# A change to a kernel

A Trainium2 kernel in raw Bass. Each change is traced through the code before it is run; then its result is given, and at the end why.

## The inputs

From the reference program:

~~~python
D_MODEL = 1024
BATCH = 1
SEQ = 256
DEPTH = 2
GRID_W = 64
CTX_LEN = 256
N_HEADS = 8
N_KV_HEADS = 2
HEAD_DIM = 64
GROUP = N_HEADS // N_KV_HEADS
ATTN_W = N_HEADS * HEAD_DIM
KV_W = N_KV_HEADS * HEAD_DIM
CONV_W = D_MODEL // 2
CONV_K = 3
WINDOW = 128
BLOCK = 128
D_FF = 2816
ROPE_THETA = 10000.0
EPS = 1e-6
N_MOD = 9
NEG_INF = -1e30
PROJ_SIZES = (ATTN_W, KV_W, KV_W, CONV_W, CONV_W, CONV_W, D_MODEL, D_MODEL)
PROJ_W = ATTN_W + 2 * KV_W + 3 * CONV_W + 2 * D_MODEL
kernel_name = 'hybrid_dit_gqa_sink_shortconv_macaron'
_drawn_inputs = setup_inputs
def setup_inputs(seed: int = 0) -> dict:
    key = jax.random.key(seed)
    ks = jax.random.split(key, 20)
    def nrm(k, shape, scale):
        return jax.random.normal(k, shape, jnp.float32) * scale
    return {
        'x': nrm(ks[0], (BATCH, SEQ, D_MODEL), 1.0),
        'c': nrm(ks[1], (BATCH, D_MODEL), 1.0),
        'ctx': nrm(ks[2], (BATCH, CTX_LEN, D_MODEL), 1.0),
        'c_ctx': nrm(ks[3], (D_MODEL,), 1.0),
        'w_ada': nrm(ks[4], (DEPTH, D_MODEL, N_MOD * D_MODEL), 0.5 * D_MODEL ** -0.5),
        'b_ada': nrm(ks[5], (DEPTH, N_MOD * D_MODEL), 0.02),
        'norm_w': 1.0 + nrm(ks[6], (DEPTH, 3, D_MODEL), 0.02),
        'ffn1_wi': nrm(ks[7], (DEPTH, D_MODEL, 2 * D_FF), D_MODEL ** -0.5),
        'ffn1_wo': nrm(ks[8], (DEPTH, D_FF, D_MODEL), D_FF ** -0.5),
        'w_in': nrm(ks[9], (DEPTH, D_MODEL, PROJ_W), D_MODEL ** -0.5),
        'conv_w': nrm(ks[10], (DEPTH, CONV_K, CONV_W), CONV_K ** -0.5),
        'sink': nrm(ks[11], (DEPTH, N_HEADS), 0.5),
        'w_oa': nrm(ks[12], (DEPTH, ATTN_W, D_MODEL), ATTN_W ** -0.5),
        'w_ob': nrm(ks[13], (DEPTH, CONV_W, D_MODEL), CONV_W ** -0.5),
        'w_out': nrm(ks[14], (DEPTH, D_MODEL, D_MODEL), D_MODEL ** -0.5),
        'ffn2_wi': nrm(ks[15], (DEPTH, D_MODEL, 2 * D_FF), D_MODEL ** -0.5),
        'ffn2_wo': nrm(ks[16], (DEPTH, D_FF, D_MODEL), D_FF ** -0.5),
        'final_norm_w': 1.0 + nrm(ks[17], (D_MODEL,), 0.02),
    }
def setup_inputs(seed=0):
    import zlib
    import numpy as np
    out = dict(_drawn_inputs(seed))
    spreads = {}
    factors = {'ctx': 3.357, 'norm_w': 4.582, 'sink': 8.0, 'final_norm_w': 2.88}
    for name, (base, spread) in spreads.items():
        noise = np.random.default_rng([zlib.crc32(name.encode()), seed]).standard_normal(out[name].shape)
        drawn = base * np.exp(spread * noise) if base else spread * noise
        out[name] = __import__('jax').numpy.asarray(drawn.astype(out[name].dtype))
    for name, factor in factors.items():
        out[name] = (out[name] * factor).astype(out[name].dtype)
    return out
~~~

## The kernel

This version passes the check below. Parts that the changes do not touch are left out, as marked.

~~~python
from contextlib import ExitStack
import numpy as np
import concourse.bass as bass
from concourse import mybir
P = 128
F32 = mybir.dt.float32
F32R = mybir.dt.float32r
ALU = mybir.AluOpType
ACT = mybir.ActivationFunctionType
AX_X = mybir.AxisListType.X
D = 1024
DC = D // P
SEQ = 256
CTX = 256
TOK = SEQ + CTX
DEPTH = 2
NMOD = 9
# ... lines 18 to 23 left out
DFF = 2816
FC = DFF // P
GROUPS = FC // 2
# ... lines 27 to 36 left out
RING = 4
PIECE = 8 * P
V_NORM, V_CONV, V_FIN, V_C = 0, 48, 72, 80
V_BADA = 96
NVEC = V_BADA + DEPTH * NMOD * DC
# ... lines 42 to 57 left out
SHORT_AT = 112
def span(t):
    at = SHORT_AT if t == SEQ else 0
    return slice(at, at + t)
WI_P, WO_P, OA_P, OB_P, OUT_P = 4 * GROUPS, FC, CC, CC, DC
UNITS = ["kv", "q0", "q1", "c0", "u0", "b0", "c1", "u1", "b1"] + [f"g{i}" for i in range(8)]
PROJ_P = 2 * len(UNITS)
ACT_UNITS = [u for u, k in enumerate(UNITS) if k[0] in "qkcg"]
DVE_UNITS = [u for u, k in enumerate(UNITS) if k[0] in "ub"]
def piece_plan():
    first, n, ways = {}, 0, []
    for l in range(DEPTH):
        for name, count in (("wi1", WI_P), ("wo1", WO_P), ("proj", PROJ_P), ("oa", OA_P), ("ob", OB_P),
                            ("out", OUT_P), ("wi2", WI_P), ("wo2", WO_P)):
            first[name, l] = n
            ways += [4 if name == "proj" and 2 <= j < 6 else 2 if name == "oa" else 1 for j in range(count)]
            n += count
    at, loaded = [0] * RING, []
    for j, w in enumerate(ways):
        at[j % RING] += 16 * w
# ... lines 78 to 84 stand in the diff
    return (m + 4) % 8
def build(nc, x, c, ctx, c_ctx, w_ada, b_ada, norm_w, ffn1_wi, ffn1_wo, w_in, conv_w, sink, w_oa, w_ob, w_out,
          ffn2_wi, ffn2_wo, final_norm_w, consts, out):
    stack = ExitStack()
    with stack:
        def sb(name, shape, dt=F32):
            return stack.enter_context(nc.sbuf_tensor(name, shape, dt))
# ... lines 92 to 99 stand in the diff
        T = sb("T", [P, 4, TOK])
        cst = sb("cst", [P, N_CONST])
        VT = sb("VT", [P, NVEC])
        mod = sb("mod", [P, DEPTH * NMOD, DC, 2])
        normA = sb("normA", [P, DC, 2])
        gateH = sb("gateH", [P, DC, 2])
        cact = sb("cact", [P, 2, DC])
        sinkP = sb("sinkP", [P, DEPTH * HEADS])
        sinkN = sb("sinkN", [P, DEPTH * HEADS])
# ... lines 109 to 125 stand in the diff
            with ExitStack() as s:
                def mb(name, shape, dt=F32):
                    return s.enter_context(nc.sbuf_tensor(name, shape, dt))
                QH = mb("QH", [P, 4, TOK], F32R)
                QL = mb("QL", [P, 4, TOK], F32R)
                KH = mb("KH", [P, TOK], F32R)
                KL = mb("KL", [P, TOK], F32R)
                V32 = mb("V32", [P, TOK])
                VH = mb("VH", [P, 4, P], F32R)
                VL = mb("VL", [P, 4, P], F32R)
# ... lines 136 to 140 left out
                with ExitStack() as s2:
                    GB = s2.enter_context(nc.sbuf_tensor("GB", [P, DC, TOK], F32))
# ... lines 143 to 146 left out
            with ExitStack() as s:
                xin = s.enter_context(nc.sbuf_tensor("xin", [P, 4, D], F32))
                vin = s.enter_context(nc.sbuf_tensor("vin", [P, 3, P], F32))
                ada0a = s.enter_context(nc.sbuf_tensor("ada0a", [P, 4, D], F32))
                s.enter_context(nc.sbuf_tensor("around_rows", [P, 9, P], F32))
                ada0b = s.enter_context(nc.sbuf_tensor("ada0b", [P, 8, D], F32))
            with ExitStack() as s:
                yout = s.enter_context(nc.sbuf_tensor("yout", [P, 2, D], F32))
        ps = [stack.enter_context(nc.psum_tensor(f"ps{i}", [P, TOK], F32)) for i in range(8)]
# ... lines 156 to 162 stand in the diff
        lo_done = sem("lo_done")
        w_used = sem("w_used")
        in_vec, in_x, in_c, in_sink = sem("in_vec"), sem("in_x"), sem("in_c"), sem("in_sink")
        ada0_loaded = [sem(f"ada0_loaded{i}") for i in range(4)]
        ada_loaded = [sem(f"ada_loaded{i}") for i in range(4)]
        ada_used = sem("ada_used")
        bank5_zero = sem("bank5_zero")
# ... lines 170 to 175 stand in the diff
        x_ready = sem("x_ready")
        sq_done = sem("sq_done")
        sq_four = sem("sq_four")
        sq_pair = sem("sq_pair")
        mean_mm = sem("mean_mm")
        rms = sem("rms")
        rms_diag = sem("rms_diag")
        rms_row = sem("rms_row")
        hp_done = sem("hp_done")
        h_hi, h_lo = sem("h_hi"), sem("h_lo")
        a_out, g_silu = sem("a_out"), sem("g_silu")
        g_prod, g_hi, g_lo = sem("g_prod"), sem("g_hi"), sem("g_lo")
        acc_mm = sem("acc_mm")
        oa_out, ob_out, ob_sum = sem("oa_out"), sem("ob_out"), sem("ob_sum")
        m_hi, m_lo = sem("m_hi"), sem("m_lo")
        proj_act, proj_dve = sem("proj_act"), sem("proj_dve")
        rope_mm, rope_done, q_hi, q_lo = sem("rope_mm"), sem("rope_done"), sem("q_hi"), sem("q_lo")
        v_T, v_hi, v_lo = sem("v_T"), sem("v_hi"), sem("v_lo")
        y_hi, y_lo = sem("y_hi"), sem("y_lo")
        s_mm, s_max, p_exp, p_norm = sem("s_mm"), sem("s_max"), sem("p_exp"), sem("p_norm")
        pt_mm, pt_hi, pt_lo = sem("pt_mm"), sem("pt_hi"), sem("pt_lo")
        pv_mm, o_hi, o_lo = sem("pv_mm"), sem("o_hi"), sem("o_lo")
        vec_step = sem("vec_step")
        fin_ready, fin_T, fin_out, stored = sem("fin_ready"), sem("fin_T"), sem("fin_out"), sem("stored")
        def wait(eng, s, v):
            if not isinstance(v, int) or v > 0:
                eng.wait_ge(s, v)
        T_AFTER = [TOK, TOK, TOK, TOK, TOK, SEQ, SEQ]
        T_NORM = [TOK, TOK, TOK, TOK, TOK, SEQ, SEQ]
        def halves(t):
            return t // SEQ
        def x_count(r, m):
            n = sum(DC * (1 if q == 0 else halves(T_AFTER[q])) for q in range(r))
            return n + (m + 1) * (1 if r == 0 else halves(T_AFTER[r]))
        def h_count(v, m):
            return sum(DC * halves(T_NORM[q]) for q in range(v)) + (m + 1) * halves(T_NORM[v])
        def h_span(v, hf):
            at = hf * SEQ + (SHORT_AT if T_NORM[v] == SEQ else 0)
# ... lines 214 to 230 left out
        def _(sp):
# ... lines 232 to 266 left out
            def ffn_loads(l, name, wi, wo):
                n0 = FIRST["wi" + name, l]
                def group(i, half):
                    for j in range(2 * half, 2 * half + 2):
                        load_columns(n0, j, wi, half, i * (2 * P) + (j % 2) * DFF, i)
# ... lines 272 to 285 left out
            for l in range(DEPTH):
# ... lines 287 to 289 left out
                for u, kind in enumerate(UNITS[:9]):
                    i = int(kind[1]) if kind != "kv" else 0
                    for kh in range(2):
                        if kind[0] == "q":
                            n = n0 + 2 * u + kh
                            slot_free(n, 0)
                            dst = raw[:, n % RING, :].rearrange("p (k b r d) -> p k b r d", k=4, b=2, r=2)
                            for b in range(2):
                                for r in range(2):
                                    col = Q0 + (2 * i + b + 4 * r) * HD
                                    sp.dma_start(dst[:, :, b, r, :], wv[:, 4 * kh:4 * kh + 4, col:col + HD]
                                                 ).then_inc(loaded[n % RING], 16)
# ... lines 302 to 307 left out
                for b in range(4):
                    n = FIRST["oa", l] + b
                    slot_free(n, 0)
                    for r in range(2):
                        sp.dma_start(raw[r * HD:(r + 1) * HD, n % RING, :],
                                     w_oa[l, (b + 4 * r) * HD:(b + 4 * r + 1) * HD, :]).then_inc(loaded[n % RING], 16)
                for k in range(4):
                    load_rows(FIRST["ob", l], k, w_ob[l], k)
                for k in range(DC):
                    load_rows(FIRST["out", l], k, w_out[l], k)
                ffn_loads(l, "2", ffn2_wi[l], ffn2_wo[l])
            for tb in range(2):
                sp.wait_ge(fin_out, 2 * tb + 2)
                sp.dma_start(out[0, tb * P:(tb + 1) * P, :], yout[:, tb, :]).then_inc(stored, 16)
# ... lines 322 to 337 stand in the diff
                    if i < 2:
                        pool.wait_ge(sq_done, DC * v + k + 1)
                    else:
                        pool.wait_ge(sq_four, 3 * v + 2)
# ... lines 342 to 361 stand in the diff
            mm = nc.tensor.matmul
            def triple(dst, wa, wb, ra, rb, start, stop, group_check=True):
                kw = {} if group_check else {"skip_group_check": True}
# ... lines 365 to 399 stand in the diff
                pe.wait_ge(lo_done, i * 4 + (n0 + j + 1))
                for k in range(4):
                    if k == 2 and midway is not None:
                        midway()
                    kk = 4 * kh + k
                    ws = [slice(k * 2 * P + b * P, k * 2 * P + (b + 1) * P) for b in range(2)]
                    if v is not None:
                        pe.wait_ge(h_hi, h_count(v, kk))
                        for b, w in enumerate(ws):
                            mm(ps[banks + b][:, 0:t], wH[:, s, w], hH[:, kk, cs], start=(kk == 0), stop=False,
                               skip_group_check=True)
                            mm(ps[banks + b][:, 0:t], wL[:, s, w], hH[:, kk, cs], start=False, stop=False,
                               skip_group_check=True)
                        pe.wait_ge(h_lo, h_count(v, kk))
                        for b, w in enumerate(ws):
                            last = mm(ps[banks + b][:, 0:t], wH[:, s, w], hL[:, kk, cs], start=False,
                                      stop=(kk == DC - 1), skip_group_check=True)
                        continue
                    for b, w in enumerate(ws):
                        last = triple(ps[banks + b][:, 0:t], wH[:, s, w], wL[:, s, w], hH[:, kk, cs], hL[:, kk, cs],
                                      kk == 0, kk == DC - 1, False)
                last.then_inc(w_used, 1)
            def rows_piece(n0, j, k, ra, rb, t, start, stop, i=0, bank_wait=None):
                s = (n0 + j) % RING
                pe.wait_ge(lo_done, i * 4 + (n0 + j + 1))
                for m in range(DC):
                    if bank_wait is not None:
                        bank_wait(m)
                    last = triple(ps[bank_of(m)][:, 0:t], wH[:, s, m * P:(m + 1) * P], wL[:, s, m * P:(m + 1) * P],
# ... lines 429 to 433 left out
                last.then_inc(w_used, 1)
            def last_rows(n0, k, ra, rb, t):
                pe.wait_ge(lo_done, n0 + k + 2)
                for m in range(DC):
                    for kk in (k, k + 1):
                        s = (n0 + kk) % RING
                        ws = slice(m * P, (m + 1) * P)
                        last = triple(ps[bank_of(m)][:, 0:t], wH[:, s, ws], wL[:, s, ws], ra[:, kk, span(t)], rb[:, kk, span(t)],
                                      False, kk == k + 1, False)
                    if m < DC - 1:
                        last.then_inc(acc_mm, 1)
                last.then_inc(w_used, 2)
            def keep_busy(n):
                for _ in range(n):
                    mm(ps[7][:, 0:P], ident, cst[:, 0:P], start=True, stop=True, skip_group_check=True)
            def mean_squares(v):
                t = T_NORM[v]
                wait(pe, x_ready, x_count(v, 0))
                for i, m in enumerate(SUM_TILES):
                    if v > 0 and i == 2:
                        keep_busy(BUSY[0])
                    if i == 0:
                        pe.wait_ge(sq_four, 3 * (v + 1))
                    else:
                        pe.wait_ge(sq_pair, 2 * v + i)
                    for tb in range(t // P):
# ... lines 460 to 466 stand in the diff
                for hf in range(halves(t)):
                    cs = slice(hf * SEQ, (hf + 1) * SEQ)
# ... lines 469 to 475 stand in the diff
                spread_roots(v)
            def ffn(f, v):
# ... lines 478 to 484 stand in the diff
                        wait(pe, x_ready, x_count(v, DC - 1))
                    else:
                        pe.wait_ge(a_out, i * 2 + 2 * GROUPS * f)
                    for j in range(4):
                        if j == 1 and not (static and i == 0):
# ... lines 490 to 525 stand in the diff
                    if m == 6:
                        pe.wait_ge(g_silu, 2 * GROUPS * (f + 1))
                pe.wait_ge(g_lo, 2 * GROUPS * (f + 1) - 2)
                for j in range(RING):
                    rows_piece(n0, j, j, GH, GL, t, j == 0, False, bank_wait=bank_wait if j == 0 else None)
                with pe.Fori(1, FC // RING) as i:
                    for j in range(RING):
                        rows_piece(n0, j, i * RING + j, GH, GL, t, False, False, i)
                pe.wait_ge(g_lo, 2 * GROUPS * (f + 1))
                last_rows(n0, FC - 2, GH, GL, t)
            def rope(l, bi):
# ... lines 537 to 540 left out
                mm(ps[4 + o % 2][:, 0:SEQ], rotM, T[:, min(bi, 3), 0:SEQ], start=True, stop=True).then_inc(rope_mm, 1)
# ... lines 542 to 548 left out
            def scores(l, s):
# ... lines 550 to 554 left out
                for j in range(tiles(l)):
                    if s > 0:
                        pe.wait_ge(pt_lo, tile_count(l, s - 1, j))
                    for q in range(2 if j == 2 else 1):
# ... lines 559 to 561 left out
                        dst = ps[4 + j][:, 0:TOK] if j < 2 else ps[6][:, q * CTX:(q + 1) * CTX]
                        last = triple(dst, QH[rows, b, qs], QL[rows, b, qs], KH[rows, keys], KL[rows, keys], True, True)
                    last.then_inc(s_mm, 1)
            def transpose_probs(l, s):
                for j in range(tiles(l)):
                    pe.wait_ge(p_norm, tile_count(l, s, j))
                    for q in range(4):
                        src = T[:, j, q * P:(q + 1) * P] if j < 2 else \
                            T[:, 2, (q % 2) * CTX + (q // 2) * P:(q % 2) * CTX + (q // 2 + 1) * P]
                        last = nc.tensor.transpose(ps[4 + j][:, q * P:(q + 1) * P], src, ident)
                    last.then_inc(pt_mm, 1)
            def weigh_values(l, s):
# ... lines 574 to 576 left out
                for kb in range(4):
                    ks = slice(kb * P, (kb + 1) * P)
                    last = triple(ps[7][:, 0:SEQ].rearrange("p (t q) -> p t q", t=2), VH[:, kb, :], VL[:, kb, :],
                                  PTH[:, 0:2, ks], PTL[:, 0:2, ks], kb == 0, kb == 3)
                if l == 0:
                    for kb in range(2):
                        ks = slice(kb * CTX, (kb + 1) * CTX)
                        last = triple(ps[7][:, SEQ:TOK], VH[:, 2 + kb, :], VL[:, 2 + kb, :],
                                      PTH[:, 2, ks], PTL[:, 2, ks], kb == 0, kb == 1)
                last.then_inc(pv_mm, 1)
            def mixers(l):
                v = 3 * l + 1
                t = TOK if l == 0 else SEQ
                n0 = FIRST["proj", l]
                pe.wait_ge(x_ready, x_count(v, DC - 1))
# ... lines 592 to 597 stand in the diff
                            last = nc.tensor.transpose(ps[6][:, tb * P:(tb + 1) * P], V32[:, tb * P:(tb + 1) * P],
                                                       ident)
                        last.then_inc(v_T, 1)
                    if h in (5, 7):
                        rope(l, h - 5)
                        rope(l, h - 4)
                    s, stage = divmod(h - HEAD0, 3)
# ... lines 605 to 617 left out
                for k in range(4):
                    rows_piece(FIRST["oa", l] + k, 0, k, QH, QL, t, k == 0, k == 3, bank_wait=oa_bank if k == 0 else None)
# ... lines 620 to 635 left out
            for l in range(DEPTH):
                last = nc.tensor.transpose(ps[6][:, 96 + 72 * l:96 + 72 * (l + 1)], vin[0:72, 1 + l, :],
# ... lines 638 to 640 left out
            for m in range(DC):
                if m >= 4:
                    pe.wait_ge(x_ready, m - 3)
                for tb in range(4):
                    last = nc.tensor.transpose(ps[m % 4][:, tb * P:(tb + 1) * P], xin[:, tb, m * P:(m + 1) * P], ident)
# ... lines 646 to 667 left out
        def _(act):
# ... lines 669 to 701 left out
            def silu_evac(f, t, i):
                static = isinstance(i, int)
# ... lines 704 to 707 left out
                for b in range(2):
                    act.wait_ge(g_prod, i * 2 + (2 * GROUPS * f + b + 1))
                    if static:
                        dst = GH[:, 2 * i + b, span(t)]
                    else:
                        dst = GH[:, bass.ds(i * 2 + b, 1), span(t)].rearrange("p a t -> p (a t)")
                    av(dst, T[:, 2 + b, 0:t], ACT.Copy).then_inc(g_hi, 1)
            def ffn_act(f, v):
# ... lines 716 to 723 left out
                def group(i):
                    hi(n0, 2, i)
                    hi(n0, 3, i)
                    silu_evac(f, t, i - 1)
                    hi(n0, 4, i)
                    hi(n0, 5, i)
                    value_evac(i)
# ... lines 731 to 840 left out
            for l in range(DEPTH):
# ... lines 842 to 847 left out
                shift_act(3 * l + 2, FIRST["wi2", l])
# ... lines 849 to 851 left out
        def _(dve):
            tt, ts, stt = nc.vector.tensor_tensor, nc.vector.tensor_scalar, nc.vector.scalar_tensor_tensor
            steps = [0]
            def mark(ins):
                steps[0] += 1
                ins.then_inc(vec_step, 1)
            def settle():
                dve.wait_ge(vec_step, steps[0])
            def lo(n0, j=0, i=0):
                s = (n0 + j) % RING
                if n0 + j >= PIECES and isinstance(i, int):
# ... lines 863 to 886 stand in the diff
                    add_pair(v, 4)
                add_pair(v, 6)
                dve.wait_ge(rms, v + 1)
                nb = 2 * t // P
                mark(nc.vector.reciprocal(root[:, 1, 0:nb], root[:, 0, 0:nb]))
                settle()
# ... lines 893 to 901 stand in the diff
                                                                                 ).broadcast_to([P, nk, 2]),
                         ALU.add, ALU.mult))
                settle()
            def final_scale():
                t = T_NORM[6]
                dve.wait_ge(rms_row, sum(T_NORM) // SEQ)
                for m in range(DC):
                    if m >= 2:
                        dve.wait_ge(fin_T, 2 * (m - 1))
                    stt(T[:, m % 2, 0:t], X[:, m, 0:t], VT[:, V_FIN + m:V_FIN + m + 1], ps[4][:, 0:t],
                        ALU.mult, ALU.mult).then_inc(fin_ready, 1)
            def scale_dve(v, n0):
                t = T_NORM[v]
                mi = 9 * (v // 3) + 3 * (v % 3)
                dve.wait_ge(rms_row, sum(T_NORM[:v + 1]) // SEQ)
                def scaled(m):
                    for hf in range(halves(t)):
                        cs = slice(hf * SEQ, (hf + 1) * SEQ)
                        stt(T[:, m % 2, cs], X[:, m, cs], normA[:, m, hf:hf + 1], ps[4][:, cs],
                            ALU.mult, ALU.mult).then_inc(hp_done, 1)
                def low(m):
                    for hf in range(halves(t)):
                        cs = slice(hf * SEQ, (hf + 1) * SEQ)
                        dve.wait_ge(h_hi, h_count(v, m) - halves(t) + hf + 1)
                        stt(hL[:, m, h_span(v, hf)], T[:, m % 2, cs], mod[:, mi, m, hf:hf + 1],
                            hH[:, m, h_span(v, hf)].bitcast(F32),
                            ALU.add, ALU.subtract).then_inc(h_lo, 1)
                scaled(0)
                for m in range(DC):
                    if v == 0 and m == 1:
                        lo(1)
                    if v == 0 and m == 3:
# ... lines 934 to 939 stand in the diff
                            dve.wait_ge(h_lo, h_count(v, m - 1))
# ... lines 941 to 946 stand in the diff
                        lo(n0 + 3)
            def add_pair(v, m):
                t = T_NORM[v]
                dve.wait_ge(sq_done, DC * v + m + 2)
                tt(squares[m][:, 0:t], squares[m][:, 0:t], squares[m + 1][:, 0:t], ALU.add).then_inc(sq_pair, 1)
            def residual(r):
# ... lines 953 to 959 stand in the diff
                    wait_chunk(dve, l, ("wo1", "out", "wo2")[q], m)
                    for hf in range(halves(t)):
                        cs = slice(hf * SEQ, (hf + 1) * SEQ)
                        stt(X[:, m, cs], ps[bank_of(m)][:, cs], gateH[:, m, hf:hf + 1], X[:, m, cs],
                            ALU.mult, ALU.add).then_inc(x_ready, 1)
                    if m == 6:
                        add_pair(r, 4)
            def product(f, t, i):
                for b in range(2):
                    dve.wait_ge(g_silu, i * 2 + (2 * GROUPS * f + b + 1))
                    dve.wait_ge(a_out, i * 2 + (2 * GROUPS * f + b + 1))
                    tt(T[:, 2 + b, 0:t], T[:, 2 + b, 0:t], T[:, b, 0:t], ALU.mult).then_inc(g_prod, 1)
                for b in range(2):
                    dve.wait_ge(g_hi, i * 2 + (2 * GROUPS * f + b + 1))
                    if isinstance(i, int):
                        high, low = GH[:, 2 * i + b, span(t)], GL[:, 2 * i + b, span(t)]
                    else:
                        high = GH[:, bass.ds(i * 2 + b, 1), span(t)].rearrange("p a t -> p (a t)")
                        low = GL[:, bass.ds(i * 2 + b, 1), span(t)].rearrange("p a t -> p (a t)")
                    tt(low, T[:, 2 + b, 0:t], high.bitcast(F32), ALU.subtract).then_inc(g_lo, 1)
            def ffn_dve(f, v):
# ... lines 981 to 1018 stand in the diff
                t = TOK if l == 0 else SEQ
                for bi in bis:
                    o = (bi + 1) % 5
                    dve.wait_ge(rope_mm, 5 * l + o + 1)
                    w = T[:, min(bi, 3), 0:SEQ]
                    mark(tt(ropeT[:, bi % 2, :], ps[4 + o % 2][:, 0:SEQ], sinT, ALU.mult))
                    mark(tt(w, w, cosT, ALU.mult))
                    settle()
                    tt(w, w, ropeT[:, bi % 2, :], ALU.add).then_inc(rope_done, 1)
                for bi in bis:
                    dve.wait_ge(q_hi, 5 * l + (bi + 1) % 5 + 1)
                    if bi < 4:
                        tt(QL[:, bi, 0:t], T[:, bi, 0:t], QH[:, bi, 0:t].bitcast(F32), ALU.subtract).then_inc(q_lo, 1)
                    else:
                        tt(KL[:], T[:, 3, :], KH[:].bitcast(F32), ALU.subtract).then_inc(q_lo, 1)
            def conv_taps(l, pair):
                segs = 2 if l == 0 else 1
                for k in range(CONV_K):
                    for b in range(2):
                        tap = VT[:, V_CONV + (l * CONV_K + k) * CC + 2 * pair + b:][:, 0:1]
                        src = cU[:, b, 0:segs, k:k + SEQ]
                        dst = cY[:, b, 0:segs * SEQ].rearrange("p (s t) -> p s t", s=segs)
# ... lines 1041 to 1050 left out
            def mixers_dve(l):
# ... lines 1052 to 1071 left out
                def maxima(s):
# ... lines 1073 to 1076 left out
                    for j in range(tiles(l)):
                        if j == 2:
                            dve.wait_ge(s_mm, tile_count(l, s, 2))
                            nq, src = 2, ps[6][:].rearrange("p (q k) -> p q k", q=2)
                        else:
                            if j == 0:
                                settle()
                            nq, src = 1, ps[4 + j][:]
# ... lines 1085 to 1149 left out
                def branch_sum(m):
                    dve.wait_ge(ob_out, 8 * l + m + 1)
                    tt(GB[:, m, 0:t], GB[:, m, 0:t], GA[:, m, 0:t], ALU.add).then_inc(ob_sum, 1)
# ... lines 1153 to 1163 left out
                lo(FIRST["out", l] + 2)
                branch_sum(1)
                for m in range(1, DC):
                    if m + 1 < DC:
                        branch_sum(m + 1)
                    branch_low(m)
                    if m == 3:
                        lo(FIRST["out", l] + 3)
# ... lines 1172 to 1177 stand in the diff
            for m in range(DC):
                dve.wait_ge(x_T, m + 1)
                nc.vector.tensor_copy(X[:, m, :], ps[m % 4][:]).then_inc(x_ready, 1)
            roots_dve(0)
            dve.wait_ge(in_sink, 16)
            mark(ts(sinkN[:], sinkP[:], -1.0, None, ALU.mult))
            dve.wait_ge(vec_out, 1)
            lo(0)
            rows_evac(0)
            ada_evac(0)
            scale_vector(0, 1, slice(0, 4))
            for l in range(DEPTH):
                if l > 0:
                    scale_vector(3 * l)
                scale_dve(3 * l, FIRST["wi1", l])
# ... lines 1193 to 1199 left out
                if l == 0:
                    dve.wait_ge(x_ready, x_count(2, DC - 1))
                    nc.vector.memset(ps[5][:], 0.0).then_inc(bank5_zero, 1)
# ... lines 1203 to 1229 left out
~~~

## The check

Each version is built for the chip and then run in the instruction-level simulator with its race detector on. The run must end, and the outputs must be finite and agree with the reference within bounds. A version can fail by a data race, a semaphore race, a deadlock, NaN or inf, wrong values, a read of memory that it has not written, or a refusal by the build. The simulator fills memory that was never written with NaN and refuses most reads of bytes that still belong to an earlier tile.

## Change 1, to the kernel above

~~~diff
--- before.py
+++ after.py
@@ -78,7 +78,15 @@
         loaded.append(at[j % RING])
     return first, loaded, n
 FIRST, LOADED, PIECES = piece_plan()
-ADA_IN_FFN = {0: (2, 7, 1), 1: (9, 9, 0)}
+ADA_BATCHES = ((0, "wi", 2, 4), (0, "wo", 6, 2), (1, "wi", 8, 4), (1, "wo", 12, 2), (2, "wi", 14, 4))
+def ada_batch(f, which):
+    return next((b for b, (g, w, _, _) in enumerate(ADA_BATCHES) if (g, w) == (f, which)), None)
+def ada_before(b):
+    return sum(count for _, _, _, count in ADA_BATCHES[:b])
+def ada_ready(u):
+    if u < 2:
+        return 2
+    return 2 * (2 + next(b for b, (_, _, first, count) in enumerate(ADA_BATCHES) if first <= u < first + count))
 HEAD0 = 8
 STEP_HEAD = [b + 4 * r for b in range(4) for r in range(2)]
 def bank_of(m):
@@ -92,8 +100,12 @@
         def sem(name):
             return stack.enter_context(nc.semaphore(name))
         X = sb("X", [P, DC, TOK])
-        hH = sb("hH", [P, DC, TOK], F32R)
-        hL = sb("hL", [P, DC, TOK], F32R)
+        with ExitStack() as r:
+            hH = r.enter_context(nc.sbuf_tensor("hH", [P, DC, TOK], F32R))
+            hL = r.enter_context(nc.sbuf_tensor("hL", [P, DC, TOK], F32R))
+        adaW = sb("adaW", [P, 4, D])
+        acc2 = sb("acc2", [P, 2, D])
+        sb("low_back", [P, 2, D])
         raw = sb("raw", [P, RING, PIECE])
         wH = sb("wH", [P, RING, PIECE], F32R)
         wL = sb("wL", [P, RING, PIECE], F32R)
@@ -109,17 +121,20 @@
         epsT = sb("epsT", [P, 1])
         root = sb("root", [P, 2, 8])
         stat = sb("stat", [P, 6, 4])
-        sb("to_row", [P, 112])
+        oneh = sb("oneh", [P, 16])
+        sb("to_row", [P, 96])
         with ExitStack() as r:
-            adaA = r.enter_context(nc.sbuf_tensor("adaA", [P, 2, D], F32))
+            acc = r.enter_context(nc.sbuf_tensor("acc", [P, 2, D], F32))
             with ExitStack() as s:
                 GH = s.enter_context(nc.sbuf_tensor("GH", [P, FC, TOK], F32R))
                 GL = s.enter_context(nc.sbuf_tensor("GL", [P, FC, TOK], F32R))
             with ExitStack() as s:
-                s.enter_context(nc.sbuf_tensor("hidden_front", [P, FC - 4, TOK], F32))
+                s.enter_context(nc.sbuf_tensor("products_front", [P, FC - 6, TOK], F32))
+                adaA = s.enter_context(nc.sbuf_tensor("adaA", [P, D], F32))
                 rowS = s.enter_context(nc.sbuf_tensor("rowS", [P, TOK], F32))
-                s.enter_context(nc.sbuf_tensor("hidden_mid", [P, 3 + FC - 4, TOK], F32))
-                adaB = s.enter_context(nc.sbuf_tensor("adaB", [P, 2, D], F32))
+                adaB = s.enter_context(nc.sbuf_tensor("adaB", [P, D], F32))
+                s.enter_context(nc.sbuf_tensor("products_mid", [P, 1 + FC - 4, TOK], F32))
+                adaC = s.enter_context(nc.sbuf_tensor("adaC", [P, 2, D], F32))
             with ExitStack() as s:
                 s.enter_context(nc.sbuf_tensor("before_squares", [P, 36, TOK], F32))
                 sqT = s.enter_context(nc.sbuf_tensor("sqT", [P, 4, TOK], F32))
@@ -156,7 +171,8 @@
         cosT, sinT = cst[:, 0:SEQ], cst[:, SEQ:2 * SEQ]
         o = 2 * SEQ
         ada0 = [ada0a[:, k] for k in range(4)] + [ada0b[:, k] for k in range(8)] + [xin[:, k] for k in range(4)]
-        ada = [adaA[:, 0], adaA[:, 1], adaB[:, 0], adaB[:, 1]]
+        ada_wi = [adaA[:], adaB[:], adaC[:, 0], adaC[:, 1]]
+        ada_wo = [adaW[:, k] for k in range(4)]
         rotM, ident, meanM, mask0, mask1 = (cst[:, o + j * P:o + (j + 1) * P] for j in range(5))
         loaded = [sem(f"loaded{i}") for i in range(RING)]
         hi_done = sem("hi_done")
@@ -170,6 +186,9 @@
         row_out = sem("row_out")
         ada_T = sem("ada_T")
         ada_part = sem("ada_part")
+        acc_step = sem("acc_step")
+        ada_red = sem("ada_red")
+        oneh_set = sem("oneh_set")
         ada_out = sem("ada_out")
         vec_T, vec_out, c_silu = sem("vec_T"), sem("vec_out"), sem("c_silu")
         x_T = sem("x_T")
@@ -322,16 +341,23 @@
             sp.wait_ge(stored, 32)
         @block.gpsimd
         def _(pool):
-            def load_ada(mi, k, base, i=None):
-                l, j = mi
-                need = 4 * base + k // 2 - 1
-                if i is None:
-                    wait(pool, ada_used, need)
-                    src = w_ada[l, k * P:(k + 1) * P, j * D:(j + 1) * D]
+            def load_ada(b):
+                f, which, first, count = ADA_BATCHES[b]
+                name = "12"[f % 2]
+                if b == 0:
+                    pool.wait_ge(ada_used, 8)
+                elif which == "wi":
+                    pool.wait_ge(w_used, FIRST["wi" + name, f // 2])
                 else:
-                    pool.wait_ge(ada_used, i * 4 + need)
-                    src = w_ada[l, k * P:(k + 1) * P, bass.ds(i * D + j * D, D)]
-                pool.dma_start(ada[k % 4], src).then_inc(ada_loaded[k % 4], 16)
+                    pool.wait_ge(w_used, FIRST["wo" + name, f // 2])
+                for u in range(count):
+                    l, j = divmod(first + u, NMOD)
+                    for k in range(DC):
+                        n = DC * (ada_before(b) + u) + k
+                        if n >= 4:
+                            pool.wait_ge(acc_step, 2 * (n - 4) + 2)
+                        pool.dma_start((ada_wi if which == "wi" else ada_wo)[k % 4],
+                                       w_ada[l, k * P:(k + 1) * P, j * D:(j + 1) * D]).then_inc(ada_loaded[k % 4], 16)
             def add_squares(v):
                 t = T_NORM[v]
                 for i, (m, k) in enumerate(((0, 1), (2, 3), (0, 2))):
@@ -342,20 +368,15 @@
                     nc.gpsimd.tensor_tensor(squares[m][:, 0:t], squares[m][:, 0:t], squares[k][:, 0:t], ALU.add
                                             ).then_inc(sq_four, 1)
             add_squares(0)
-            pool.wait_ge(ada_used, 8)
-            for k in range(4):
-                pool.dma_start(ada[k], w_ada[0, k * P:(k + 1) * P, 2 * D:3 * D]).then_inc(ada_loaded[k], 16)
-            for k in range(4, DC):
-                load_ada((0, 2), k, 2)
-            with pool.Fori(1, 7) as i:
-                for k in range(DC):
-                    load_ada((0, 2), k, 2, i)
+            load_ada(0)
+            load_ada(1)
             add_squares(1)
             add_squares(2)
-            with pool.Fori(0, NMOD) as i:
-                for k in range(DC):
-                    load_ada((1, 0), k, 9, i)
-            for v in range(3, 7):
+            load_ada(2)
+            load_ada(3)
+            add_squares(3)
+            load_ada(4)
+            for v in range(4, 7):
                 add_squares(v)
         @block.tensor
         def _(pe):
@@ -365,35 +386,34 @@
                 mm(dst, wa, ra, start=start, stop=False, **kw)
                 mm(dst, wa, rb, start=False, stop=False, **kw)
                 return mm(dst, wb, ra, start=False, stop=stop, **kw)
-            def ada_pair(p, base, i=None):
-                first = i is None and base < 2
+            def ada_pair(p, base):
                 for k in (2 * p, 2 * p + 1):
-                    if first:
-                        pe.wait_ge(ada0_loaded[2 * base + k // 4], 32)
-                        continue
-                    count = 16 * (2 * (base - 2) + k // 4 + 1)
-                    pe.wait_ge(ada_loaded[k % 4], count if i is None else i * 32 + count)
+                    pe.wait_ge(ada0_loaded[2 * base + k // 4], 32)
                 if p == 0:
-                    if i is None:
-                        wait(pe, row_out, base)
-                    else:
-                        pe.wait_ge(row_out, i + base)
+                    wait(pe, row_out, base)
                 for k in (2 * p, 2 * p + 1):
-                    src = ada0[8 * base + k] if first else ada[k % 4]
                     for h in range(2):
                         g = 2 * (k % 2) + h
-                        last = mm(ps[5][32 * g:32 * g + 2, :], cact[:, :, k], src[:, h * TOK:(h + 1) * TOK],
+                        last = mm(ps[5][32 * g:32 * g + 2, :], cact[:, :, k], ada0[8 * base + k][:, h * TOK:(h + 1) * TOK],
                                   start=(p == 0), stop=(p == 3), skip_group_check=True)
                 last.then_inc(ada_used, 1)
-            def ada_turn(base, i=None):
-                pe.wait_ge(row_out, base + 1 if i is None else i + (base + 1))
-                if i is None:
-                    wait(pe, ada_out, base)
-                else:
-                    pe.wait_ge(ada_out, i + base)
+            def ada_turn(n):
+                pe.wait_ge(row_out, n + 1)
+                wait(pe, ada_out, n if n < 2 else 2 * n - 2)
                 for q in range(4):
                     last = nc.tensor.transpose(ps[6][:, q * P:(q + 1) * P], rowS[:, q * P:(q + 1) * P], ident)
                 last.then_inc(ada_T, 1)
+            def ada_reduce(src, steps, at, start=False):
+                pe.wait_ge(acc_step, steps)
+                for v in range(2):
+                    for h in range(2):
+                        g = 2 * v + h
+                        last = mm(ps[5][32 * g:32 * g + 4, :], oneh[:, at:at + 4],
+                                  src[:, v, h * TOK:(h + 1) * TOK], start=start, stop=True, skip_group_check=True)
+                last.then_inc(ada_red, 1)
+            def ada_reduce_late(b):
+                for u in range(2):
+                    ada_reduce(acc[:] if u == 0 else acc2[:], 2 * DC * (ada_before(b) + u + 1), 3 - u, start=(u == 0))
             def columns_piece(n0, j, banks, kh, t, i=0, v=None, midway=None, cs=None):
                 cs = slice(0, t) if cs is None else cs
                 s = (n0 + j) % RING
@@ -460,7 +480,10 @@
                         last = mm(ps[4][:, 2 * tb:2 * tb + 2], squares[m][:, tb * P:(tb + 1) * P], meanM[:, 0:2],
                                   start=(i == 0 and tb == 0), stop=(m == SUM_TILES[-1]), skip_group_check=True)
                 last.then_inc(mean_mm, 1)
-                if v > 0:
+                if v in (1, 3):
+                    wait(pe, x_ready, x_count(v, 2))
+                    ada_reduce_late(v)
+                elif v > 0:
                     keep_busy(BUSY[1])
             def spread_roots(v):
                 t = T_NORM[v]
@@ -469,7 +492,9 @@
                     pe.wait_ge(rms_diag, sum(T_NORM[:v]) // P + 2 * (hf + 1))
                     mm(ps[4][:, cs], meanM, T[:, 2, cs], start=True, stop=True, skip_group_check=True
                        ).then_inc(rms_row, 1)
-                if v < 6:
+                if v in (1, 3):
+                    ada_turn(2 + v)
+                elif v < 6:
                     keep_busy(BUSY[2])
             def norm_pe(v):
                 mean_squares(v)
@@ -478,7 +503,7 @@
                 l, name = f // 2, "12"[f % 2]
                 t = T_NORM[v]
                 n0 = FIRST["wi" + name, l]
-                def group(i, ada_base=None, turn_base=None):
+                def group(i, turn=None):
                     static = isinstance(i, int)
                     first = static and n0 == i == 0
                     if static and i == 0:
@@ -490,36 +515,28 @@
                             pe.wait_ge(g_silu, i * 2 + 2 * GROUPS * f)
                         columns_piece(n0, j, 2 * (j % 2), j // 2, t, i, v if static and i == 0 and j in (0, 2) else None,
                                       (lambda: ada_turn(1)) if first and j == 1 else None, span(t))
-                        if ada_base is not None:
-                            if static:
-                                ada_pair(j, ada_base + i)
-                            else:
-                                ada_pair(j, ada_base, i)
-                        if turn_base is not None and j == 0:
-                            if static:
-                                ada_turn(turn_base + i - 1)
-                            else:
-                                ada_turn(turn_base - 1, i)
+                        if turn is not None and j == 1:
+                            ada_turn(turn)
                         if first and j == 0:
                             for p in range(4):
                                 ada_pair(p, 1)
-                ada0, count, g0 = ADA_IN_FFN.get(f, (None, 0, 0))
-                if g0:
-                    group(0)
-                if count:
-                    pe.wait_ge(bank5_zero, f + 1)
-                    group(g0, ada0 - g0)
-                    with pe.Fori(g0 + 1, g0 + count) as i:
-                        group(i, ada0 - g0, ada0 - g0)
-                    group(g0 + count, None, ada0 - g0)
+                b = ada_batch(f, "wi")
+                group(0)
+                if b is None:
+                    with pe.Fori(1, GROUPS) as i:
+                        group(i)
                 else:
-                    group(0)
-                if g0 + count + 1 < GROUPS:
-                    with pe.Fori(g0 + count + 1, GROUPS) as i:
-                        group(i)
+                    pe.wait_ge(oneh_set, 1)
+                    pe.wait_ge(bank5_zero, f + 2)
+                    for p in range(4):
+                        group(2 * p + 1)
+                        group(2 * p + 2)
+                        ada_reduce(acc[:], 2 * DC * (ada_before(b) + p + 1), 3 - p, start=(p == 0))
+                    group(GROUPS - 2, 2 + b)
+                    group(GROUPS - 1)
                 n0 = FIRST["wo" + name, l]
-                if count:
-                    pe.wait_ge(ada_out, ada0 + count)
+                if b is not None:
+                    pe.wait_ge(ada_out, 2 * (b + 2))
                 def bank_wait(m):
                     if m == 4:
                         pe.wait_ge(a_out, 2 * GROUPS * (f + 1))
@@ -592,6 +609,8 @@
                 for h in range(PROJ_P):
                     u, kh = h // 2, h % 2
                     if h == 3:
+                        if l == 0:
+                            pe.wait_ge(ada_out, ada_ready(7))
                         rope(l, 4)
                         pe.wait_ge(proj_act, 26 * l + 2)
                         for tb in range(4):
@@ -863,24 +882,52 @@
                     return
                 dve.wait_ge(hi_done, i * 4 + (n0 + j + 1))
                 tt(wL[:, s, :], raw[:, s, :], wH[:, s, :].bitcast(F32), ALU.subtract).then_inc(lo_done, 1)
-            def rows_evac(base, i=None):
-                dve.wait_ge(ada_used, 4 * (base + 1) if i is None else i * 4 + 4 * (base + 1))
-                if i is not None or base > 0:
-                    dve.wait_ge(ada_T, base if i is None else i + base)
+            def rows_evac(base):
+                dve.wait_ge(ada_used, 4 * (base + 1))
+                if base > 0:
+                    dve.wait_ge(ada_T, base)
                 nc.vector.tensor_copy(rowS[:], ps[5][:]).then_inc(row_out, 1)
-            def ada_evac(base, i=None):
-                dve.wait_ge(ada_T, base + 1 if i is None else i + (base + 1))
-                if i is None:
-                    dst = mod[:, 0:2, 4 * base:4 * base + 4]
-                    bias = VT[:, V_BADA:V_BADA + 2 * DC].rearrange("p (j k) -> p j k", j=2)[:, :, 4 * base:4 * base + 4]
-                else:
-                    dst = mod[:, bass.ds(i + base, 1)].rearrange("p a (h q) v -> p (a h) q v", h=2)
-                    bias = VT[:, bass.ds(i * DC + (V_BADA + base * DC), DC)].rearrange("p (h q) -> p h q", h=2)
+            def ada_evac(base):
+                dve.wait_ge(ada_T, base + 1)
+                dst = mod[:, 0:2, 4 * base:4 * base + 4]
+                bias = VT[:, V_BADA:V_BADA + 2 * DC].rearrange("p (j k) -> p j k", j=2)[:, :, 4 * base:4 * base + 4]
                 part = ps[6][:].rearrange("p (q e h r) -> p h q e r", q=4, e=2, h=2)
                 bias = bias.unsqueeze(3).broadcast_to([P, 2, 4, 2])
                 tt(dst, part[:, :, :, 0, 0:2], bias, ALU.add).then_inc(ada_part, 1)
-                dve.wait_ge(ada_part, base + 1 if i is None else i + (base + 1))
+                dve.wait_ge(ada_part, base + 1)
                 tt(dst, part[:, :, :, 1, 0:2], dst, ALU.add).then_inc(ada_out, 1)
+            def batch_rows(b):
+                dve.wait_ge(ada_red, ada_before(b + 1))
+                dve.wait_ge(ada_T, 2 + b)
+                nc.vector.tensor_copy(rowS[:], ps[5][:]).then_inc(row_out, 1)
+            def batch_evac(b):
+                _, _, first, count = ADA_BATCHES[b]
+                dve.wait_ge(ada_T, 3 + b)
+                part = ps[6][:].rearrange("p (q v h u) -> p v u h q", q=4, v=2, h=2)
+                at = V_BADA + DC * first
+                bias = VT[:, at:at + DC * count].rearrange("p (u h q) -> p u h q", u=count, h=2)
+                for v in range(2):
+                    dst = mod[:, first:first + count, :, v].rearrange("p u (h q) -> p u h q", h=2)
+                    tt(dst, part[:, v, 0:count], bias, ALU.add).then_inc(ada_out, 1)
+            def ada_tile(dst, src, k, n, p=None):
+                def at(value):
+                    return value if p is None else p * (2 * DC) + value
+                load = 16 * (n // 4 + 1)
+                dve.wait_ge(ada_loaded[k % 4], load if p is None else p * 32 + load)
+                if k == 0:
+                    before = n // DC
+                    if dst is not acc:
+                        before -= 1
+                    if p is not None:
+                        dve.wait_ge(ada_red, p + before) if before else None
+                    else:
+                        wait(dve, ada_red, before)
+                for v in range(2):
+                    if k == 0:
+                        ts(dst[:, v, :], src, cact[:, v, k:k + 1], None, ALU.mult).then_inc(acc_step, 1)
+                    else:
+                        dve.wait_ge(acc_step, at(2 * n - 1 + v))
+                        stt(dst[:, v, :], src, cact[:, v, k:k + 1], dst[:, v, :], ALU.mult, ALU.add).then_inc(acc_step, 1)
             def roots_dve(v):
                 t = T_NORM[v]
                 if v == 0:
@@ -893,9 +940,11 @@
                 for tb in range(t // P):
                     ts(T[:, 2, tb * P:(tb + 1) * P], ident, root[:, 1, 2 * tb:2 * tb + 1], float(D),
                        ALU.mult, ALU.mult).then_inc(rms_diag, 1)
+                if v in (1, 3):
+                    batch_rows(v)
             def scale_vector(v, need=None, ks=slice(0, DC)):
                 mi = 9 * (v // 3) + 3 * (v % 3)
-                dve.wait_ge(ada_out, mi + 2 if need is None else need)
+                dve.wait_ge(ada_out, ada_ready(mi + 1) if need is None else need)
                 nk = ks.stop - ks.start
                 mark(stt(normA[:, ks], mod[:, mi + 1, ks], 1.0,
                          VT[:, V_NORM + v * DC + ks.start:V_NORM + v * DC + ks.stop].unsqueeze(2
@@ -934,6 +983,7 @@
                         low(m)
                         rows_evac(1)
                         ada_evac(1)
+                        nc.vector.memset(ps[5][:], 0.0).then_inc(bank5_zero, 1)
                         scale_vector(0, 2, slice(4, DC))
                     if m + 1 < DC:
                         if m >= 1:
@@ -941,6 +991,10 @@
                         scaled(m + 1)
                     if v > 0 or m != 3:
                         low(m)
+                    if v in (1, 3) and m == 2:
+                        batch_evac(v)
+                        if v == 3:
+                            nc.vector.memset(ps[5][:], 0.0).then_inc(bank5_zero, 1)
                     if m == 3:
                         lo(n0 + 2)
                     if m == 6:
@@ -953,7 +1007,7 @@
                 t = T_AFTER[r]
                 l, q = (r - 1) // 3, (r - 1) % 3
                 mi = 9 * l + 3 * q + 2
-                dve.wait_ge(ada_out, mi + 1)
+                dve.wait_ge(ada_out, ada_ready(mi))
                 mark(ts(gateH[:], mod[:, mi], 0.5, None, ALU.mult))
                 settle()
                 for m in range(DC):
@@ -981,38 +1035,51 @@
                 l, name = f // 2, "12"[f % 2]
                 t = T_NORM[v]
                 n0 = FIRST["wi" + name, l]
-                def group(i, ada0=None):
-                    if ada0 is not None:
-                        rows_evac(ada0 - 1, i)
+                b = ada_batch(f, "wi")
+                def tile(k, p):
+                    if p is not None:
+                        ada_tile(acc, ada_wi[k % 4], k, DC * ada_before(b) + k, p)
+                def group(i, k=0, p=None):
                     lo(n0, 2, i)
+                    tile(k, p)
                     lo(n0, 3, i)
+                    tile(k + 1, p)
                     product(f, t, i - 1)
-                    if ada0 is not None:
-                        ada_evac(ada0 - 1, i)
                     lo(n0, 4, i)
+                    tile(k + 2, p)
                     lo(n0, 5, i)
+                    tile(k + 3, p)
                 lo(n0, 4)
                 lo(n0, 5)
-                ada0, count, g0 = ADA_IN_FFN.get(f, (None, 0, 0))
-                if g0:
-                    group(1)
-                if count:
-                    with dve.Fori(g0 + 1, g0 + count + 1) as i:
-                        group(i, ada0 - g0)
-                if g0 + count + 1 < GROUPS - 1:
-                    with dve.Fori(g0 + count + 1, GROUPS - 1) as i:
+                if b is None:
+                    with dve.Fori(1, GROUPS - 1) as i:
                         group(i)
+                else:
+                    with dve.Fori(0, 4) as p:
+                        group(p * 2 + 1, 0, p)
+                        group(p * 2 + 2, 4, p)
+                    batch_rows(b)
+                    group(GROUPS - 2)
                 i = GROUPS - 1
                 lo(n0 + 4 * i + 2)
                 lo(n0 + 4 * i + 3)
                 product(f, t, i - 1)
+                if b is not None:
+                    batch_evac(b)
                 lo(n0 + 4 * i + 4)
                 lo(n0 + 4 * i + 5)
                 product(f, t, i)
                 n0 = FIRST["wo" + name, l]
-                with dve.Fori(0, FC // RING) as i:
-                    for j in range(RING):
-                        lo(n0, 2 + j, i)
+                b = ada_batch(f, "wo")
+                if b is None:
+                    with dve.Fori(0, FC // RING) as i:
+                        for j in range(RING):
+                            lo(n0, 2 + j, i)
+                else:
+                    for j in range(FC // RING * RING):
+                        lo(n0 + 2 + j)
+                        if j < 2 * DC:
+                            ada_tile(acc if j < DC else acc2, ada_wo[j % 4], j % DC, DC * ada_before(b) + j)
                 for j in range(FC // RING * RING, FC):
                     lo(n0 + 2 + j)
             def rope_dve(l, bis):
@@ -1172,6 +1239,9 @@
                 for n in range(FIRST["out", l] + 4, FIRST["out", l] + DC + 2):
                     lo(n)
             nc.vector.memset(ps[5][:], 0.0).then_inc(bank5_zero, 1)
+            mark(nc.vector.memset(oneh[:], 0.0))
+            settle()
+            nc.vector.memset(oneh[:, 3:4], 1.0).then_inc(oneh_set, 1)
             dve.wait_ge(vec_T, 1)
             nc.vector.tensor_copy(VT[:], ps[6][:, 0:NVEC]).then_inc(vec_out, 1)
             mark(nc.vector.memset(epsT[:], EPS))
~~~

### Trace

1. The diff, in order.
   - `ADA_BATCHES` and helpers: batches (first, count) = (2,4), (6,2), (8,4), (12,2), (14,4); `ada_before` = 0, 4, 6, 10, 12.
   - `adaW` (4·D), `acc2` (2·D), `low_back` (2·D) are laid over `hH`/`hL`.
   - `oneh` takes 16 of the 112 floats of `to_row`; `acc` takes the place of `adaA`; `adaA`, `rowS`, `adaB`, `adaC` lie over GH/GL.
   - New semaphores: `acc_step`, `ada_red`, `oneh_set`.
   - Pool: `load_ada(b)` replaces the loops.
   - PE: `ada_pair` and `ada_turn` reduced; `ada_reduce` on bank 5; turns in `spread_roots` and `group`; a wait at mixer piece h == 3.
   - DVE: `batch_rows`, `batch_evac`, `ada_tile`, memsets of `ps[5]`, new ffn loops, `oneh` set-up.

2. Layout. In tiles of 512 floats after `acc`: `adaA` 16–17, `rowS` 18, `adaB` 19–20, gap 21–39, `adaC` 40–43; GH is 0–21, GL 22–43. GH 16–17 is first written by `silu_evac(8)`, after `g_prod` of group 8, which DVE makes in `group(GROUPS - 2)`, after its last tile. GH 18 follows product(9), which waits `a_out` and `g_silu` of group 9; those outputs need PE pieces j = 2, 3, issued after the j == 1 `ada_turn`, and the Trainium skill's TensorE page states that matmuls complete in program order. At start-up `adaA` and `adaB` overlap ends of `ada0a` and `ada0b`; `pool.wait_ge(ada_used, 8)` covers all eight `ada_pair` calls. `adaW` + `acc2` + `low_back` = 8·D floats, equal to `hH` + `hL` (2·8·512 = 8192). The layout closes.

3. Counts. `row_out`: 1, 2, then 3+b. `ada_turn(2+b)` waits 3+b, which matches. `ada_out`: 2 after the first two, two per batch, so 2(b+2), matching `ada_ready`. `ada_turn(n)` waits 2n−2: n=2 gives 2, n=6 gives 10, both right. `bank5_zero`: set-up 1, `scale_dve(0)` 2, mixers 3, `scale_dve(3)` 4; ffn waits f+2 = 2, 3, 4.

4. Values. `oneh` has 1 in column 3. For u = 0, `oneh[:, 3:7]` puts the sum in row 0 and zeros in rows 1–3; u = 3 uses `0:4`, row 3. Only u = 0 has `start`. The four g outputs lie at partitions 0, 32, 64, 96, distinct quadrants, so per the skill's PSUM page no `first_mm` clears another's bits, and later ones add. The evacuation pattern `(q v h u)` fits row 32(2v+h)+u; the destination chunk h·4+q fits column h·512+q·128. Operands are fp32 from SBUF into PSUM, legal.

5. Late batches. After ffn 0, `ps[5]` held wo chunk m = 1. `ada_reduce_late` waits `x_count(v, 2)`, so residual reads of banks 5 and 6 are done. Leftover rows are finite and their transposed columns are not read. `hL` is rewritten only after `rms_row`, which PE issues after the reduce. Does the mixer's V transpose overwrite `ps[6]` early? `pe.wait_ge(ada_out, ada_ready(7))` = 6 covers `batch_evac(1)`. Closed.

6. Loads. For n ≥ 4, Pool waits `acc_step` 2(n−4)+2, both products of tile n−4, which shared the slot. DVE waits `ada_loaded[k % 4]` at p·32 + 16(n//4+1). For b = 0, p = 1, k = 0: 48; slot 0 has then had n = 0, 4, 8, so 48. Right. Nothing here involves PE.

7. Accumulator reuse in the wi loops. DVE runs `group(p * 2 + 1, 0, p)`, `group(p * 2 + 2, 4, p)`. Each trip begins with `ts(dst[:, v, :], src, ...)` at k == 0, overwriting both halves of `acc`. PE reads `acc` for trip p after `group(2 * p + 2)` through `ada_reduce(acc[:], 2 * DC * (ada_before(b) + p + 1), ...)`. The write after read needs PE to DVE order, meant to be `ada_red`:
   `dve.wait_ge(ada_red, p + before) if before else None`.
   For b = 2, before = 6: waits 6, 7, 8, 9, correct. For b = 4, before = 12: waits 12 to 15, correct. For b = 0, n = k = 0, so before = 0 and the Python conditional emits no wait at all, in the whole `Fori`. Trip p = 0 needs none. Trips 1, 2, 3 need `ada_red` ≥ 1, 2, 3.

8. Question: does another wait order it in ffn 0? Take p = 1. DVE enters group 3: `lo(n0, 2, 3)`, piece 14, then `tile(0, p)` writes `acc`. `lo` waits `hi_done` ≥ 15. The `hi` body is left out; what the ring of four needs for slot 14 % 4 is piece 10, which is group 2, j = 2. PE then still has group 2's j = 3 (piece 11) and after it the reduce for p = 0. Piece 11's release is first needed by `lo(n0, 3, 3)`, which stands after `tile(0)`; even that release is attached to piece 11's last matmul, before the reduce. The release that would follow the reduce is piece 12's, for piece 16, at `lo(n0, 4, 3)`.

9. Remaining waits before that `ts`. `ada_loaded[0]` ≥ 48 leads back to Pool and then `acc_step` of DVE itself. `product(f, t, 1)` in group 2 waits `a_out` and `g_silu` of group 1, and these come from PE before group 2. `acc_step` ≥ 16 makes PE's read wait for DVE's sixteenth step; it does not stop DVE going to 17 and 18. No PE completion after the reduce reaches DVE before the overwrite.

10. Timing for trip 1. DVE finishes step 16 in group 2, then needs piece 10 released, one `lo` over 1024 floats and the first `ts`. PE after piece 10 has piece 11: 4 k-steps, 2 banks, 3 products = 24 matmuls of 512 columns, then the reduce. The overwrite most likely comes first, and in either order the accesses to `acc` are unordered. Trips 2 and 3 repeat it.

11. Rest. The wo path is static: for j = 0, b = 1, `wait(dve, ada_red, 4)` guards `acc`; for `acc2`, before = 5 − 1 = 4, with no earlier reader pending. `oneh` is settled between its two writes, and PE waits `oneh_set`. No cycle appears: PE's wait on `acc_step` needs DVE pieces only up to PE group 2p+3, j = 1, whose slots hold finished pieces.

12. Weighing. Layout, counts and values close; the one open place is `acc` in batch 0, where the wait vanishes because before is zero. It would also spoil modulations 2–4, but the detector meets the unordered DVE write and PE read first. The forecast is a data race on `acc` in the first ffn.

Verdict before the run: it fails with a data race (chance of passing: 5 in 100).

### Result

The version failed with a data race.

~~~text
RaceCondition: Single-core race (core 0)
WRITE(acc) without proper synchronization with prior op READ(acc) which is PE instruction #386, but this WRITE is only synchronized with PE instructions through #361.
Prior Instruction I-1537 :  PE Matmult wait:S[acc_step]>=16 out=[dt.float32@ps5_set:[[512, 4], [1, 512]]] in=[dt.float32@acc_set:[[2048, 128], [1, 512]], dt.float32@oneh_set+3:[[16, 128], [1, 4]]] start_tensor_calc=True stop_tensor_calc=True tile_size=(128, 32) tile_position=(0, 0) 
Current Instruction I-11636 : DVE TensorScalarPtr wait:S[ada_loaded0]>=R[DVE_tmp_11633] out=[dt.float32@acc_set:[[2048, 128], [1, 1024]]] in=[dt.float32@adaA_set:[[1024, 128], [1, 1024]], dt.float32@cact_set:[[16, 128], [1, 1]]] op0=AluOpType.mult reverse0=False op1=AluOpType.bypass reverse1=False apply_transpose=False is_tensor_scalar_addr=False is_scalar_tensor_tensor=False is_tensor_tensor_scan=False negate_second_output=False  update:S[acc_step]++1
~~~

## Trying a fix

Step 7 found it: the unordered READ(acc) is PE's reduction waiting for `acc_step` 16, trip 0 of batch 0; the WRITE(acc) is DVE's `k == 0` multiply, whose `ada_red` wait vanished because `before` is 0. Waiting for `p + before` in every trip closes it.

~~~diff
--- before.py
+++ after.py
@@ -920,5 +920,5 @@
                         before -= 1
                     if p is not None:
-                        dve.wait_ge(ada_red, p + before) if before else None
+                        dve.wait_ge(ada_red, p + before)
                     else:
                         wait(dve, ada_red, before)
~~~

Batch 0 now waits for 0, 1, 2 and 3 reductions, so each overwrite of `acc` follows PE's previous read. At trip 1, PE needs pieces only through 11 and `acc_step` 16, all supplied by DVE before that wait, so no cycle appears. The new risks are a register wait for zero at trip 0 and a second fault hidden behind the first, perhaps in left-out lines. Batches 2 and 4 already use this form, which favours passing. Chance of passing: 85 in 100.

The patched version passed the check.

The pass confirms that the `ada_red` wait was the missing order, that a wait for 0 at trip 0 is harmless, and that no second fault shows in the check; the patched version was not run on a chip. The patch cures the fault. It gives up DVE's start on the next sum before PE has read the last one, which was the fault itself. The loop stays whole, and batches 2 and 4 wait as before. The argument before the run that no cycle appears also passes through `hi`, whose body is left out, so for that part the pass is the evidence.

## Why change 1 failed

The rule comes from the message: DVE's restart of `acc` must be ordered after PE's last read of it. Before the change no such pair existed: PE summed the tiles in PSUM, and `ada_used` held each reload back until PE had read the slot. PE's own wait on `acc_step` only holds the read after the sum; it does not stop DVE from going on. The Trainium skill's overview says engines run in parallel and unsynced access to the same memory is a real hazard, so a chip could reduce overwritten sums; not run.

The trace in hindsight. Step 7 decided it, and steps 8 and 9, which hold, showed that no other wait replaces the dropped one. Step 8 rested partly on the left-out body of `hi`, and inferred that piece 10's release is the last PE event DVE has seen; the gap from #361 to #386, 25, equals step 10's 24 matmuls plus one reduce matmul and supports that. Step 10's "The overwrite most likely comes first" was a guess: the message lists the read as the prior op and shows only that the order is not enforced. Its "Trips 2 and 3 repeat it" follows from the code but is not named by the message. Step 6's "Nothing here involves PE" is too wide: `load_ada` opens each batch with a wait on `ada_used` or `w_used`, which PE raises. Batch 0's later waits are on `acc_step` alone, and its opening `ada_used` wait comes before any reduction, so the verdict does not change. That tile n−4 "shared the slot" is true of the buffer only within a batch, since the batches alternate between `ada_wi` and `ada_wo`. The patched version, which changes that one wait, bears out the closings on layout, counts and deadlock within the check.

To carry over. When a semaphore target is a loop register plus a base, test the case where the base is zero: a guard that skips the wait on a zero base also drops it for later trips, which here need 1, 2 and 3. For each buffer restarted in a loop, find the wait, or the chain of waits, that orders the overwrite after the other engine's read.
